# A change to a kernel

A Trainium2 kernel in Tile. Each change is traced through the code before it is run; then its result is given, and at the end why.

## The inputs

From the reference program:

~~~python
D_MODEL = 1024
BATCH = 1
SEQ = 256
DEPTH = 2
HEAD_DIM = 64
A_HEADS = 8
A_KV = 2
B_HEADS = 8
B_KV = 2
C_HEADS = 16
D_FF = 2816
GRID_W = 64
Q_BLOCK = 128
WINDOW = 128
NA_KH = 8
NA_KW = 16
ROPE_THETA = 10000.0
EPS = 1e-6
EVEN_IN = (A_HEADS + 2 * A_KV + B_HEADS + 2 * B_KV) * HEAD_DIM
EVEN_OUT = (A_HEADS + B_HEADS) * HEAD_DIM
ODD_IN = 3 * C_HEADS * HEAD_DIM
ODD_OUT = C_HEADS * HEAD_DIM
NEG_INF = -1e30
kernel_name = "hybrid_axial_window_neighbourhood_encoder"
_drawn_inputs = setup_inputs
def setup_inputs(seed: int = 0) -> dict:
    key = jax.random.key(seed)
    ks = iter(jax.random.split(key, 32))
    f32 = jnp.float32
    n_even = (DEPTH + 1) // 2
    n_odd = DEPTH // 2
    def w(shape, fan_in):
        return jax.random.normal(next(ks), shape, f32) * (fan_in ** -0.5)
    def gain(shape):
        return 1.0 + 0.1 * jax.random.normal(next(ks), shape, f32)
    return {
        "x": jax.random.normal(next(ks), (BATCH, SEQ, D_MODEL), f32),
        "ffn1_norm": gain((DEPTH, D_MODEL)),
        "ffn1_w_gate": w((DEPTH, D_MODEL, D_FF), D_MODEL),
        "ffn1_w_up": w((DEPTH, D_MODEL, D_FF), D_MODEL),
        "ffn1_w_down": w((DEPTH, D_FF, D_MODEL), D_FF),
        "mix_norm": gain((DEPTH, D_MODEL)),
        "ffn2_norm": gain((DEPTH, D_MODEL)),
        "ffn2_w_gate": w((DEPTH, D_MODEL, D_FF), D_MODEL),
        "ffn2_w_up": w((DEPTH, D_MODEL, D_FF), D_MODEL),
        "ffn2_w_down": w((DEPTH, D_FF, D_MODEL), D_FF),
        "even_w_in": w((n_even, D_MODEL, EVEN_IN), D_MODEL),
        "a_q_norm": gain((n_even, HEAD_DIM)),
        "a_k_norm": gain((n_even, HEAD_DIM)),
        "b_sink": 0.5 * jax.random.normal(next(ks), (n_even, B_HEADS), f32),
        "even_w_out": w((n_even, EVEN_OUT, D_MODEL), EVEN_OUT),
        "odd_w_qkv": w((n_odd, D_MODEL, ODD_IN), D_MODEL),
        "c_rel_bias": 0.1 * jax.random.normal(next(ks), (n_odd, C_HEADS, 2 * NA_KH - 1, 2 * NA_KW - 1), f32),
        "odd_w_out": w((n_odd, ODD_OUT, D_MODEL), ODD_OUT),
        "final_norm": gain((D_MODEL,)),
    }
def setup_inputs(seed=0):
    import zlib
    import numpy as np
    out = dict(_drawn_inputs(seed))
    spreads = {}
    factors = {'a_q_norm': 7.02, 'a_k_norm': 7.752, 'b_sink': 42.889, 'c_rel_bias': 3.317}
    for name, (base, spread) in spreads.items():
        noise = np.random.default_rng([zlib.crc32(name.encode()), seed]).standard_normal(out[name].shape)
        drawn = base * np.exp(spread * noise) if base else spread * noise
        out[name] = __import__('jax').numpy.asarray(drawn.astype(out[name].dtype))
    for name, factor in factors.items():
        out[name] = (out[name] * factor).astype(out[name].dtype)
    return out
~~~

## The kernel

This version passes the check below. Parts that the changes do not touch are left out, as marked.

~~~python
from contextlib import ExitStack
import numpy as np
import concourse.bass as bass
import concourse.tile as tile
from concourse import mybir
F32 = mybir.dt.float32
F32R = mybir.dt.float32r
BF16 = mybir.dt.bfloat16
AF = mybir.ActivationFunctionType
ALU = mybir.AluOpType
AX = mybir.AxisListType
PSUM = bass.MemoryType.PSUM
P = 128
T = 256
NT = 2
D = 1024
KD = D // P
FF = 2816
HD = 64
GRID_W = 64
ROWS = T // GRID_W
EPS = 1e-6
THETA = 10000.0
# ... lines 24 to 35 stand in the diff
        inv = f(THETA) ** (-np.arange(0, dim, 2, dtype=f) / f(dim))
        a = pos.astype(f)[:, None] * inv[None, :]
        return np.cos(a), np.sin(a)
    pos = np.arange(T)
    c1, s1 = angles(pos, HD)
# ... lines 41 to 46 left out
    tab = np.stack([ax_c, ax_s, ro_c, ro_s, ro_c * f(SCALE), ro_s * f(SCALE)], 1)
    tab = tab.reshape(NT, P, 6, HD).transpose(1, 0, 2, 3).reshape(P, NT * 6 * HD)
    ident = np.eye(P, dtype=f)
# ... lines 50 to 58 left out
    mats = np.concatenate([ident, far0, far1, near], 1)
# ... lines 60 to 63 left out
class Trunk:
    def __init__(self, ctx, tc, a, out):
        self.ctx, self.tc, self.nc, self.a, self.out = ctx, tc, tc.nc, a, out
        pool = lambda name, bufs, **kw: ctx.enter_context(tc.tile_pool(name=name, bufs=bufs, **kw))
        self.one = pool("one", 1)
# ... lines 69 to 78 stand in the diff
    def bank(self, tag):
        return self.acc.tile([P, 512], F32, tag=tag, name=self.name(tag))
    def t(self, shape, tag, bufs=1, dtype=F32):
        return self.ph.tile(shape, dtype, tag=tag, name=self.name(tag), bufs=bufs)
    def phase(self, body, *args):
        with self.tc.tile_pool(name=self.name("phase"), bufs=1, reuse_waits="tile") as self.ph:
            body(*args)
    def spawn(self, gen, wait=0):
        task = [wait, gen]
        self.tasks.append(task)
        return task
    def step(self, task):
        try:
            task[0] = next(task[1])
# ... lines 93 to 141 stand in the diff
        self.nc.vector.tensor_tensor(lo, src, hi.bitcast(F32), op=ALU.subtract)
    def rstd(self, ss, n, width):
        nc = self.nc
        v = self.two.tile([P, 16], F32, tag="var", name=self.name("var"))
        nc.vector.tensor_scalar(v[:, :n], ss, 1.0 / width, EPS, op0=ALU.mult, op1=ALU.add)
# ... lines 147 to 161 stand in the diff
        hi = self.one.tile([P, 4, P], F32R, tag=f"hT{tt}{half}h", name=self.name("th"))
        lo = self.one.tile([P, 4, P], F32R, tag=f"hT{tt}{half}l", name=self.name("tl"))
        for j in range(4):
            b = half * 4 + j
            nc.tensor.transpose(tb[:, j * P : (j + 1) * P], self.x[tt][:, b * P : (b + 1) * P], self.ident)
        for j in range(4):
            b = half * 4 + j
            g = self.gains[:, i * KD + b : i * KD + b + 1]
            sl = slice(j * P, (j + 1) * P)
            nc.scalar.activation(hi[:, j, :], tb[:, sl], AF.Copy, scale=g)
            nc.vector.scalar_tensor_tensor(
                lo[:, j, :], tb[:, sl], g, hi[:, j, :].bitcast(F32), op0=ALU.mult, op1=ALU.subtract
            )
# ... lines 175 to 186 stand in the diff
        for i in range(n):
            self.nc.tensor.transpose(tb[:, i * P : (i + 1) * P], src[:, i * P : (i + 1) * P], self.ident)
        dest += self.split_psum(tb, n, tag)
        yield from ()
    def split_psum(self, tb, n, tag):
        hi = self.t([P, n, P], f"{tag}h", 1, F32R)
        lo = self.t([P, n, P], f"{tag}l", 1, F32R)
# ... lines 194 to 224 stand in the diff
                nc.vector.scalar_tensor_tensor(
# ... lines 226 to 237 stand in the diff
        Y = [[self.bank(("o", "s", "pj")[tt + i // 2]) for i in range(len(parts[tt]))] for tt in range(NT)]
        def use(f, tt, i):
            while len(gT[tt]) <= f:
# ... lines 241 to 298 stand in the diff
        S = self.bank("s").rearrange("p (h k) -> p h k", h=2)
        for i in range(2):
            (qh, ql), (kh, kl) = qT[b0 + i], kT(b0 + i)
            nc.tensor.matmul(S[:, i, :], qh[sl], kh[sl], start=True, stop=False)
            nc.tensor.matmul(S[:, i, :], qh[sl], kl[sl], start=False, stop=False)
            nc.tensor.matmul(S[:, i, :], ql[sl], kh[sl], start=False, stop=not masked)
            if masked:
# ... lines 306 to 322 stand in the diff
            src = S
            nc.vector.tensor_reduce(m, S, axis=AX.X, op=ALU.max, negate=True)
        else:
            grid = lambda t: t.rearrange("p (m k) -> p m k", k=GRID_W)
            src = self.t([P, 2, T], "p", 4)
# ... lines 328 to 331 left out
            mm = m
            m = self.t([P, 2], "m2", 6)
            nc.vector.tensor_scalar(m, mm, -1.0, None, op0=ALU.mult)
        by = [1.0, 1.0]
        if scale is not None:
            by = scale(tt, b0, s)
            mm = m
# ... lines 339 to 360 stand in the diff
        r = self.t([P, 2], "r", 6)
# ... lines 362 to 368 stand in the diff
        t1 = self.t([P, heads, HD], f"t1_{heads}", 2)
        t2 = self.t([P, heads, HD], f"t2_{heads}", 2)
        def times(o, i, t):
            if r is None:
                nc.vector.tensor_tensor(o, i, t, op=ALU.mult)
            else:
                nc.vector.scalar_tensor_tensor(o, i, r, t, op0=ALU.mult, op1=ALU.mult)
        times(t1, x, b(C))
        for ax in range(axial):
            w = HD // axial
            for half in range(2):
                o = slice(ax * w + half * w // 2, ax * w + (half + 1) * w // 2)
                i = slice(ax * w + (1 - half) * w // 2, ax * w + (2 - half) * w // 2)
                times(t2[:, :, o], x[:, :, i], b(S)[:, :, o])
        if heads == 8:
            view = lambda t: t.rearrange("p (s j) d -> p s j d", s=2)
            for s in range(2):
# ... lines 386 to 400 stand in the diff
            "a": [[self.gtab[:, tt, i, :] for i in range(4)] for tt in range(NT)],
            "b": [[self.tab[:, tt, i, :] for i in (4, 5, 2, 3)] for tt in range(NT)],
        }
# ... lines 404 to 454 stand in the diff
                    self.finish(task)
                return qT[g][tt]
            return self.attend(
# ... lines 458 to 493 stand in the diff
        for h in range(4):
            for j in range(2):
                off = (h0 + h) * 465 + (5 - j) * 31 - 48
                src = bass.AP(rel.tensor, rel.offset + off, [[1, 64], [31, 6], [1, 64]])
                nc.sync.dma_start(bias[64 * j : 64 * j + 64, h, :, :], src)
# ... lines 499 to 536 stand in the diff
                    if rs[tt] is None:
# ... lines 538 to 563 stand in the diff
        sq = self.one.tile([P, 512], F32, tag="sq", name=self.name("sq"))
        nc.scalar.activation(sq[:, : sl.stop - sl.start], x, AF.Square, accum_out=ss)
        nc.vector.tensor_tensor(x, x, self.last_gain[:, sl], op=ALU.mult)
        v = self.two.tile([P, 1], F32, tag="vpart", name=self.name("v"), bufs=4)
        more = EPS if sl.start == 0 else self.v
        nc.vector.tensor_scalar(v, ss, 1.0 / D, more, op0=ALU.mult, op1=ALU.add)
        self.v = v
        if sl.stop == D:
# ... lines 572 to 574 left out
            lo, hi = slice(0, 512), slice(512, 1024)
            nc.scalar.activation(self.x[tt][:, lo], self.x[tt][:, lo], AF.Copy, scale=r)
            nc.vector.tensor_scalar(self.x[tt][:, hi], self.x[tt][:, hi], r, None, op0=ALU.mult)
# ... lines 578 to 610 stand in the diff
        nc.sync.dma_start(self.tab, a["c_tab"].rearrange("p (t i d) -> p t i d", t=NT, i=6))
        m16 = one.tile([P, 3 * P], BF16, tag="m16", name="m16")
        nc.gpsimd.tensor_copy(m16, mats[:, 0 : 3 * P])
        self.ident16 = m16[:, 0:P]
        self.far = [m16[:, P : 2 * P], m16[:, 2 * P : 3 * P]]
        sink = one.tile([P, 8], F32, tag="sink", name="sink")
# ... lines 617 to 624 left out
        for tt in range(NT):
            for i in range(2):
                nc.gpsimd.tensor_tensor(self.gtab[:, tt, 2 * i, :], self.tab[:, tt, 0, :], gq[:, i, :], op=ALU.mult)
                for o in range(0, HD, 16):
                    n = o + 16 if o % 32 == 0 else o - 16
                    nc.gpsimd.tensor_tensor(
                        self.gtab[:, tt, 2 * i + 1, o : o + 16],
                        self.tab[:, tt, 1, o : o + 16],
# ... lines 633 to 647 stand in the diff
    "odd_w_qkv", "c_rel_bias", "odd_w_out", "final_norm",
]
def kernel(**inputs):
    import concourse.bacc as bacc
    from concourse.bass_utils import run_bass_kernel_spmd
# ... lines 653 to 655 left out
    given["c_rel_bias"] = np.ascontiguousarray(given["c_rel_bias"][..., ::-1])
    gains = [inputs[n][l] for l in range(2) for n in ("ffn1_norm", "mix_norm", "ffn2_norm")]
    given["gains"] = np.ascontiguousarray(np.stack(gains).reshape(6 * KD, P).T)
    for n, v in {**given, **constants()}.items():
        arrays[f"in_{n}"] = v
# ... lines 661 to 667 stand in the diff
~~~

## The check

Each version is built for the chip and then run in the instruction-level simulator with its race detector on. The run must end, and the outputs must be finite and agree with the reference within bounds. A version can fail by a data race, a semaphore race, a deadlock, NaN or inf, wrong values, a read of memory that it has not written, or a refusal by the build. The simulator fills memory that was never written with NaN and refuses most reads of bytes that still belong to an earlier tile. Tile gives a tile its slot at its first write; tiles of one tag take their slots in the order in which the code first writes them, while other ready work may be reordered; a deadlock over slots is found when the kernel is built. The race detector takes semaphore waits and drains, with what follows from them, as order. Queue order serves between TensorE's matmuls and transposes, except in the row-tile case below; on another engine it does not order a compute instruction's write after an earlier compute instruction's read, whatever the distance. It also counts as data races, when nothing orders them, two engines on one PSUM bank and 32-partition quadrant, reads included; two matmuls from different row tiles of one tiling mode into one bank and quadrant; and two Pool instructions in which different Q7 cores both read or both write the same 16 partitions, the cores being counted from each operand's start partition. A wait on an engine's compute instruction covers its earlier compute instructions. Most reads of SBUF or PSUM bytes last written under another tensor's name are refused, padding included.

## Change 1, to the kernel above

~~~diff
--- before.py
+++ after.py
@@ -24,12 +24,20 @@
 NEG = -1e30
 SCALE = HD ** -0.5
 FF_CHUNKS = [512, 512, 512, 512, 384, 384]
-UNIT = 2048
-SUB = 1024
+PIECES = 16
+AHEAD = 15
 HELD = 4
-X_WAIT, GLU_WAIT, KEY_WAIT, Q_WAIT, NAT_WAIT = 3, 3, {"a": 6, "b": 4}, 6, 4
+X_WAIT, R_WAIT, GLU_WAIT, NAT_WAIT, ROPE_WAIT = 2, 3, 2, 3, 4
+KA_WAITS = (2, 2)
+QA_WAIT = 3
 EVEN_GAP = {"a": 2, "b": 2}
-ODD_GAP = [4, 4]
+ODD_GAP = [3, 3]
+WARM = 8
+START = (8, 4, 5, 12)
+ORDERED = {mybir.EngineType.PE, mybir.EngineType.Activation, mybir.EngineType.DVE}
+class Piece:
+    def __init__(self, raw, uses, first):
+        self.raw, self.uses, self.first, self.parts = raw, uses, first, None
 def constants():
     f = np.float32
     def angles(pos, dim):
@@ -69,10 +77,11 @@
         self.two = pool("two", 2)
         self.ph = None
         self.raw = pool("raw", 3)
-        self.wp = pool("wp", 8)
+        self.wp = pool("wp", PIECES)
         self.acc = pool("acc", 2, space=PSUM)
         self.n = 0
         self.tasks = []
+        self.units, self.whole, self.queue, self.live = self.plan(), [], [], 0
     def name(self, s):
         self.n += 1
         return f"{s}_{self.n}"
@@ -93,49 +102,106 @@
         except StopIteration:
             self.tasks.remove(task)
             task[1] = None
+    def finish(self, task):
+        while task[1] is not None:
+            self.step(task)
     def tick(self):
         for task in list(self.tasks):
             task[0] -= 1
             if task[0] <= 0 and task[1] is not None:
                 self.step(task)
-    def finish(self, task):
-        while task[1] is not None:
-            self.step(task)
-    def weights(self, pieces, nk, w):
-        nc = self.nc
+        if self.live < AHEAD:
+            self.supply()
+    def plan(self):
+        a = self.a
+        def columns(w2d, spans, units=None):
+            w = sum(n for _, n in spans)
+            k = 0
+            for nk in units or [4, 4]:
+                pieces, o = [], 0
+                for c0, n in spans:
+                    src = w2d[k * P : (k + nk) * P, c0 : c0 + n].rearrange("(k p) n -> p k n", p=P)
+                    pieces.append(((slice(0, P), slice(0, nk), slice(o, o + n)), src))
+                    o += n
+                yield pieces, nk, w, [2]
+                k += nk
+        def ffn(n, l, stage):
+            c0 = 0
+            for w in FF_CHUNKS:
+                first = [1, 1, 2, 4] if stage == 0 and c0 == 0 else None
+                yield from columns(a[n + "_w_gate"][l], [(c0, w)], first)
+                yield from columns(a[n + "_w_up"][l], [(c0, w)])
+                c0 += w
+            for f in range(0, FF // P, 2):
+                src = a[n + "_w_down"][l][f * P : (f + 2) * P, :].rearrange("(k p) n -> p k n", p=P)
+                yield [(slice(0, P), src)], 2, D, [2, 3 if stage == 5 else 2]
+        def even():
+            w_in, w_out = a["even_w_in"][0], a["even_w_out"][0]
+            for spans in ([(512, 256), (1280, 256)], [(768, 512)], [(0, 512)]):
+                yield from columns(w_in, spans)
+            for g in (1, 0):
+                for nh in range(2):
+                    pieces = []
+                    for s in range(2):
+                        r0 = g * 512 + s * 256
+                        src = w_out[r0 : r0 + 256, nh * 512 : nh * 512 + 512].rearrange("(j p) n -> p j n", p=HD)
+                        pieces.append((slice(64 * s, 64 * s + 64), src))
+                    yield pieces, 4, 512, [2]
+        def odd():
+            w_qkv, w_out = a["odd_w_qkv"][0], a["odd_w_out"][0]
+            for g in range(2):
+                for i in (1, 0, 2):
+                    yield from columns(w_qkv, [(i * D + g * 512, 512)])
+            for g in range(2):
+                for nh in range(2):
+                    src = w_out[g * 512 : g * 512 + 512, nh * 512 : nh * 512 + 512].rearrange("(j p) n -> p j n", p=P)
+                    yield [(slice(0, P), src)], 4, 512, [2]
+        yield from ffn("ffn1", 0, 0)
+        yield from even()
+        yield from ffn("ffn2", 0, 2)
+        yield from ffn("ffn1", 1, 3)
+        yield from odd()
+        yield from ffn("ffn2", 1, 5)
+    def load(self):
+        unit = next(self.units, None)
+        if unit is None:
+            return
+        pieces, nk, w, uses = unit
         raw = self.raw.tile([P, nk, w], F32, tag="raw", name=self.name("raw"))
         for sl, src in pieces:
-            nc.sync.dma_start(raw[sl], src)
-        step = max(1, SUB // w)
-        parts = []
-        for k in range(0, nk, step):
-            m = min(step, nk - k)
-            hi = self.wp.tile([P, m, w], F32R, tag="hi", name=self.name("hi"))
-            lo = self.wp.tile([P, m, w], F32R, tag="lo", name=self.name("lo"))
-            nc.scalar.activation(hi, raw[:, k : k + m, :], AF.Copy)
-            nc.vector.tensor_tensor(lo, raw[:, k : k + m, :], hi.bitcast(F32), op=ALU.subtract)
-            parts += [(hi[:, i, :], lo[:, i, :]) for i in range(m)]
-        return parts
-    def columns(self, w2d, spans, unit=UNIT):
-        w = sum(n for _, n in spans)
-        nk = min(KD, unit // w)
-        if KD % nk:
-            nk = KD // 2
-        parts = []
-        for k in range(0, KD, nk):
-            pieces, o = [], 0
-            for c0, n in spans:
-                src = w2d[k * P : (k + nk) * P, c0 : c0 + n].rearrange("(k p) n -> p k n", p=P)
-                pieces.append(((slice(0, P), slice(0, nk), slice(o, o + n)), src))
-                o += n
-            parts += self.weights(pieces, nk, w)
-        return parts
-    def mm(self, ps, lh, w, first, last):
-        (h, l), (wh, wl) = lh, w
+            self.nc.sync.dma_start(raw[sl], src)
+        new = [
+            Piece(raw[:, k, c : min(c + 512, w)], uses[c // 512], k + c == 0) for k in range(nk) for c in range(0, w, 512)
+        ]
+        self.whole += new
+        self.queue += new
+    def supply(self):
+        if not self.whole:
+            return
+        piece = self.whole.pop(0)
+        if piece.first:
+            self.load()
+        w = piece.raw.shape[-1]
+        hi = self.wp.tile([P, w], F32R, tag="hi", name=self.name("hi"))
+        lo = self.wp.tile([P, w], F32R, tag="lo", name=self.name("lo"))
+        self.split(hi, lo, piece.raw)
+        piece.parts = (hi, lo)
+        self.live += 1
+    def take(self, n):
+        while len(self.queue) < n:
+            self.load()
+        got, self.queue = self.queue[:n], self.queue[n:]
+        return got
+    def mm(self, ps, lh, piece, first, last, sl=slice(None)):
+        while piece.parts is None:
+            self.supply()
+        (h, l), (wh, wl) = lh, (t[:, sl] for t in piece.parts)
         mm = self.nc.tensor.matmul
         mm(ps, h, wh, start=first, stop=False)
         mm(ps, h, wl, start=False, stop=False)
         mm(ps, l, wh, start=False, stop=last)
+        piece.uses -= 1
+        self.live -= piece.uses == 0
         self.tick()
     def split(self, hi, lo, src):
         self.nc.scalar.activation(hi, src, AF.Copy)
@@ -147,15 +213,16 @@
         r = self.two.tile([P, 16], F32, tag=f"rstd{n}", name=self.name("rstd"), bufs=4)
         nc.gpsimd.tensor_tensor(r[:, :n], v[:, :n], self.mhalf[:, :n], op=ALU.pow)
         return r
-    def row_rstd(self, tt):
+    def row_rstd(self, tt, dest):
         nc = self.nc
         ss = self.two.tile([P, 2], F32, tag="ss", name=self.name("ss"))
         for i in range(2):
             sq = self.one.tile([P, 512], F32, tag="sq", name=self.name("sq"))
             nc.scalar.activation(sq, self.x[tt][:, i * 512 : i * 512 + 512], AF.Square, accum_out=ss[:, i : i + 1])
+            yield 1
         s = self.two.tile([P, 1], F32, tag="s1", name=self.name("s1"))
         nc.vector.tensor_tensor(s, ss[:, 0:1], ss[:, 1:2], op=ALU.add)
-        return self.rstd(s, 1, D)[:, 0:1]
+        dest[tt] = self.rstd(s, 1, D)[:, 0:1]
     def prepare(self, tt, i, half, dest):
         nc = self.nc
         tb = self.bank("tp")
@@ -175,12 +242,11 @@
         dest += [(hi[:, j, :], lo[:, j, :]) for j in range(4)]
         yield from ()
     def ready(self, tt):
-        for task in self.prep[tt]:
+        for task in self.prep[tt][:2]:
             self.finish(task)
         return self.hT[tt]
     def rstd_of(self, tt):
-        if self.r[tt] is None:
-            self.r[tt] = self.row_rstd(tt)
+        self.finish(self.prep[tt][2])
         return self.r[tt]
     def split_T(self, src, n, tag, dest):
         tb = self.bank("tp")
@@ -194,31 +260,29 @@
         flat = lambda t: t.rearrange("p a b -> p (a b)")
         self.split(flat(hi), flat(lo), tb[:, : n * P])
         return [(hi[:, i, :], lo[:, i, :]) for i in range(n)]
-    def project(self, hT, w, tag):
+    def project(self, hT, pieces, tag):
         ps = self.bank(tag)
-        n = len(w)
+        n = len(pieces)
         for k in range(n):
-            self.mm(ps[:, : w[k][0].shape[-1]], hT[k], w[k], k == 0, k == n - 1)
+            self.mm(ps[:, : pieces[k].raw.shape[-1]], hT[k], pieces[k], k == 0, k == n - 1)
         return ps
     def add_to_x(self, tt, sl, ps, scale):
         self.nc.vector.scalar_tensor_tensor(
             self.x[tt][:, sl], ps, scale, self.x[tt][:, sl], op0=ALU.mult, op1=ALU.add
         )
-    def ffn(self, wg, wu, wd, first):
+    def ffn(self):
         nc = self.nc
         gT = [[], []]
         tasks = [[], []]
-        c0 = 0
         for ci, w in enumerate(FF_CHUNKS):
-            unit = 512 if first and ci == 0 else UNIT
-            G = self.columns(wg, [(c0, w)], unit)
+            G = self.take(KD)
             silu = []
             for tt in range(NT):
                 g = self.project(self.ready(tt), G, "s")
                 s = self.t([P, 512], "silu", 2)
                 nc.scalar.activation(s[:, :w], g[:, :w], AF.Silu, scale=self.rstd_of(tt))
                 silu.append(s)
-            U = self.columns(wu, [(c0, w)])
+            U = self.take(KD)
             for tt in range(NT):
                 u = self.project(self.hT[tt], U, "pj")
                 m = self.t([P, 512], "glu", 2)
@@ -226,12 +290,8 @@
                     m[:, :w], u[:, :w], self.r[tt], silu[tt][:, :w], op0=ALU.mult, op1=ALU.mult
                 )
                 tasks[tt].append(self.spawn(self.split_T(m, w // P, f"g{tt}_{ci}_", gT[tt]), GLU_WAIT))
-            c0 += w
         nf = FF // P
         W = {}
-        def rows(f0):
-            src = wd[f0 * P : (f0 + 2) * P, :].rearrange("(k p) n -> p k n", p=P)
-            W[f0], W[f0 + 1] = self.weights([(slice(0, P), src)], 2, D)
         parts = [[slice(0, 512), slice(512, 1024)] for _ in range(NT)]
         if self.stage == 6:
             parts[1] = [slice(0, 512), slice(512, 768), slice(768, 1024)]
@@ -241,58 +301,56 @@
                 self.finish(tasks[tt].pop(0))
             sl = parts[tt][i]
             ps = Y[tt][i][:, : sl.stop - sl.start]
-            self.mm(ps, gT[tt][f], (W[f][0][:, sl], W[f][1][:, sl]), f == 0, f == nf - 1)
+            at = slice(sl.start % 512, (sl.stop - 1) % 512 + 1)
+            self.mm(ps, gT[tt][f], W[f][sl.start // 512], f == 0, f == nf - 1, at)
             return ps
-        for f in range(0, nf - HELD, 2):
-            rows(f)
-            for j in range(2):
-                for tt in range(NT):
-                    for i in range(len(parts[tt])):
-                        use(f + j, tt, i)
-        for f in range(nf - HELD, nf, 2):
-            rows(f)
+        for f in range(nf - HELD):
+            W[f] = self.take(2)
+            for tt in range(NT):
+                for i in range(len(parts[tt])):
+                    use(f, tt, i)
+        for f in range(nf - HELD, nf):
+            W[f] = self.take(2)
         for tt in range(NT):
             for i, sl in enumerate(parts[tt]):
                 for f in range(nf - HELD, nf):
                     ps = use(f, tt, i)
                 self.add_to_x(tt, sl, ps, 0.5)
                 self.after(tt, sl)
-    def attend(self, qT, kT, v, tag, dest, gap, sink=None, bias=None, scale=None):
+    def attend(self, qT, kT, v, has_v, tag, dest, gap, sink=None, bias=None, scale=None):
         steps = [(tt, b0, s) for tt in range(NT) for b0 in (0, 2) for s in range(2)]
-        S, pT, O = {}, {}, {}
-        def scores(n):
-            if n < len(steps):
-                tt, b0, s = steps[n]
-                S[n] = self.scores(tt, b0, s, qT(tt), kT, sink is not None)
-                S[n] = self.softmax(S[n], tt, b0, s, sink, bias, scale)
-        def weigh(n):
-            tt, b0, _ = steps[n]
-            if b0 == 0:
-                O[tt] = self.bank("o")
-            for i in range(2):
-                for kc in range(2):
-                    for s in range(2):
-                        self.nc.tensor.matmul(
-                            O[tt][64 * s : 64 * s + 64, (b0 + i) * P : (b0 + i + 1) * P],
-                            v(b0 + i, s, kc),
-                            pT[n + s][:, i, kc, :],
-                            start=(kc == 0),
-                            stop=(kc == 1),
-                        )
-            if b0 == 2:
-                dest[tt] = self.split_psum(O[tt], 4, f"{tag}{tt}")
-        scores(0)
-        yield gap
-        scores(1)
-        yield gap
-        for n in range(len(steps)):
-            pT[n] = self.transposed(S[n])
-            scores(n + 2)
+        n = len(steps)
+        p, sums, pT, O = {}, {}, {}, {}
+        for i in range(n + 4):
+            if 0 <= i - 1 < n:
+                self.normalise(p[i - 1], *sums[i - 1])
+            if 0 <= i - 2 < n:
+                pT[i - 2] = self.transposed(p[i - 2])
+            if i < n:
+                tt, b0, s = steps[i]
+                S = self.scores(tt, b0, s, qT(tt), kT, sink is not None)
+                p[i], *sums[i] = self.exps(S, tt, b0, s, sink, bias, scale)
+            if i >= 4 and i % 2 == 0:
+                tt, b0, _ = steps[i - 4]
+                if b0 == 0:
+                    O[tt] = self.bank("o")
+                while not has_v():
+                    yield 1
+                self.weigh(O[tt], b0, v, pT[i - 4], pT[i - 3])
+                if b0 == 2:
+                    dest[tt] = self.split_psum(O[tt], 4, f"{tag}{tt}")
             yield gap
-            if n % 2 == 0 and n > 0:
-                weigh(n - 2)
-        yield gap
-        weigh(len(steps) - 2)
+    def weigh(self, O, b0, v, *pT):
+        for i in range(2):
+            for kc in range(2):
+                for s in range(2):
+                    self.nc.tensor.matmul(
+                        O[64 * s : 64 * s + 64, (b0 + i) * P : (b0 + i + 1) * P],
+                        v(b0 + i, s, kc),
+                        pT[s][:, i, kc, :],
+                        start=(kc == 0),
+                        stop=(kc == 1),
+                    )
     def scores(self, tt, b0, s, qT, kT, masked):
         nc = self.nc
         sl = slice(64 * s, 64 * s + 64)
@@ -306,17 +364,7 @@
                 far = 1 - tt
                 nc.tensor.matmul(S[:, i, far * P : far * P + P], self.ident16, self.far[tt], start=False, stop=True)
         return S
-    def transposed(self, p):
-        nc = self.nc
-        tb = self.bank("tp")
-        for i in range(2):
-            for kc in range(2):
-                o = (i * 2 + kc) * P
-                nc.tensor.transpose(tb[:, o : o + P], p[:, i, kc * P : kc * P + P], self.ident)
-        pt = self.t([P, 2, 2, P], "pt", 4)
-        nc.scalar.activation(pt.rearrange("p a b c -> p (a b c)"), tb, AF.Copy)
-        return pt
-    def softmax(self, S, tt, b0, s, sink, bias, scale):
+    def exps(self, S, tt, b0, s, sink, bias, scale):
         nc = self.nc
         m = self.t([P, 2], "m", 6)
         if bias is None:
@@ -339,22 +387,26 @@
             m = self.t([P, 2], "m2", 6)
             nc.vector.tensor_tensor(m, mm, by, op=ALU.mult)
             by = [by[:, i : i + 1] for i in range(2)]
+        e = None
         if sink is not None:
             sk = sink[:, s * 4 + b0 : s * 4 + b0 + 2]
             es = self.t([P, 2], "es", 6)
             nc.vector.scalar_tensor_tensor(es, sk, -1.0, m, op0=ALU.mult, op1=ALU.min)
             m = es
+            t = self.t([P, 2], "es2", 6)
+            nc.vector.tensor_tensor(t, sk, m, op=ALU.add)
+            e = self.t([P, 2], "es3", 6)
+            nc.scalar.activation(e, t, AF.Exp)
         p = src if bias is not None else self.t([P, 2, T], "p", 4)
         sums = self.t([P, 2], "sums", 6)
         for i in range(2):
             nc.scalar.activation(
                 p[:, i, :], src[:, i, :], AF.Exp, bias=m[:, i : i + 1], scale=by[i], accum_out=sums[:, i : i + 1]
             )
-        if sink is not None:
-            t = self.t([P, 2], "es2", 6)
-            nc.vector.tensor_tensor(t, sk, m, op=ALU.add)
-            e = self.t([P, 2], "es3", 6)
-            nc.scalar.activation(e, t, AF.Exp)
+        return p, sums, e
+    def normalise(self, p, sums, e):
+        nc = self.nc
+        if e is not None:
             tot = self.t([P, 2], "tot", 6)
             nc.vector.tensor_tensor(tot, sums, e, op=ALU.add)
             sums = tot
@@ -362,7 +414,16 @@
         nc.vector.reciprocal(r, sums)
         for i in range(2):
             nc.vector.tensor_scalar(p[:, i, :], p[:, i, :], r[:, i : i + 1], None, op0=ALU.mult)
-        return p
+    def transposed(self, p):
+        nc = self.nc
+        tb = self.bank("tp")
+        for i in range(2):
+            for kc in range(2):
+                o = (i * 2 + kc) * P
+                nc.tensor.transpose(tb[:, o : o + P], p[:, i, kc * P : kc * P + P], self.ident)
+        pt = self.t([P, 2, 2, P], "pt", 4)
+        nc.scalar.activation(pt.rearrange("p a b c -> p (a b c)"), tb, AF.Copy)
+        return pt
     def rope(self, dst, x, heads, axial, C, S, r=None):
         nc = self.nc
         b = lambda t: t.unsqueeze(1).to_broadcast([P, heads, HD])
@@ -386,15 +447,16 @@
                 nc.vector.tensor_tensor(dst[:, :, s, :], view(t1)[:, s], view(t2)[:, s], op=ALU.add)
         else:
             nc.vector.tensor_tensor(dst, t1, t2, op=ALU.add)
-    def head_rstd(self, x, n, r):
-        nc = self.nc
+    def squares(self, x, n, r):
         sq = self.t([P, n, HD], f"sq{n}", 2)
         flat = lambda t: t.rearrange("p a b -> p (a b)")
-        nc.scalar.activation(flat(sq), flat(x), AF.Square, scale=r)
+        self.nc.scalar.activation(flat(sq), flat(x), AF.Square, scale=r)
+        return sq
+    def head_rstd(self, sq, n):
         ss = self.t([P, n], f"ssq{n}", 2)
-        nc.vector.tensor_reduce(ss, sq, axis=AX.X, op=ALU.add)
-        return self.rstd(ss, n, HD)
-    def even(self, w_in, w_out, sink):
+        self.nc.vector.tensor_reduce(ss, sq, axis=AX.X, op=ALU.add)
+        return self.rstd(ss, n, HD)[:, :n]
+    def even(self, sink):
         nc = self.nc
         flat = lambda t: t.rearrange("p a b -> p (a b)")
         tab = {
@@ -404,51 +466,46 @@
         axial = {"a": 2, "b": 1}
         kT = {g: (self.t([P, T], f"kT{g}h", 1, F32R), self.t([P, T], f"kT{g}l", 1, F32R)) for g in "ab"}
         vv = {g: [self.t([P, P], f"v{g}{tt}") for tt in range(NT)] for g in "ab"}
+        qT = {g: [[], []] for g in "ab"}
+        oT = {g: [None, None] for g in "ab"}
+        by = [None, None]
         made = {"a": [], "b": []}
-        def key_T(g, tt, kr):
+        def keys(g, tt, ps, r):
+            o = 256 if g == "b" else 0
+            x = ps[:, o : o + P].rearrange("p (a b) -> p a b", a=2)
+            kr = self.t([P, 2, HD], f"kr{g}", 2)
+            nc.scalar.activation(vv[g][tt], ps[:, o + P : o + 2 * P], AF.Copy, scale=r)
+            if g == "a":
+                sq = self.squares(x, 2, r)
+                yield KA_WAITS[0]
+                n = self.head_rstd(sq, 2)
+                yield KA_WAITS[1]
+                k = self.t([P, 2, HD], "ka", 2)
+                nc.vector.scalar_tensor_tensor(
+                    k, x, r, n.unsqueeze(2).to_broadcast([P, 2, HD]), op0=ALU.mult, op1=ALU.mult
+                )
+                self.rope(kr, k, 2, axial[g], *tab[g][tt][2:])
+            else:
+                self.rope(kr, x, 2, axial[g], *tab[g][tt][2:], r)
+            yield 2
             tb = self.bank("tp")
             nc.tensor.transpose(tb[:, :P], flat(kr), self.ident)
             sl = slice(tt * P, tt * P + P)
             self.split(kT[g][0][:, sl], kT[g][1][:, sl], tb[:, :P])
-            yield from ()
-        W = self.columns(w_in, [(512, 256), (1280, 256)])
-        for tt in range(NT):
-            ps = self.project(self.ready(tt), W, "pj")
-            r = self.rstd_of(tt)
-            for g, o in (("b", 256), ("a", 0)):
-                x = ps[:, o : o + P].rearrange("p (a b) -> p a b", a=2)
-                kr = self.t([P, 2, HD], f"kr{g}", 2)
-                if g == "a":
-                    n = self.head_rstd(x, 2, r)
-                    k = self.t([P, 2, HD], "ka", 2)
-                    nc.vector.scalar_tensor_tensor(
-                        k, x, r, n[:, :2].unsqueeze(2).to_broadcast([P, 2, HD]), op0=ALU.mult, op1=ALU.mult
-                    )
-                    self.rope(kr, k, 2, axial[g], *tab[g][tt][2:])
-                else:
-                    self.rope(kr, x, 2, axial[g], *tab[g][tt][2:], r)
-                nc.scalar.activation(vv[g][tt], ps[:, o + P : o + 2 * P], AF.Copy, scale=r)
-                made[g].append(self.spawn(key_T(g, tt, kr), KEY_WAIT[g]))
-        qT = {g: [[], []] for g in "ab"}
-        by = [None, None]
-        def queries(g, c0, task):
-            W = self.columns(w_in, [(c0, 512)])
-            for tt in range(NT):
-                ps = self.project(self.hT[tt], W, "pj")
-                x = ps.rearrange("p (a b) -> p a b", a=8)
-                r = self.r[tt]
-                qr = self.t([P, 4, 2, HD], "qr", 2)
-                if g == "a":
-                    self.rope(qr, x, 8, axial[g], *tab[g][tt][:2])
-                    n = self.head_rstd(x, 8, r)
-                    by[tt] = self.t([P, 8], f"by{tt}")
-                    nc.vector.tensor_scalar(by[tt], n[:, :8], r, None, op0=ALU.mult)
-                else:
-                    self.rope(qr, x, 8, axial[g], *tab[g][tt][:2], r)
-                made[g].append(
-                    self.spawn(self.split_T(qr.rearrange("p j s d -> p (j s d)"), 4, f"qT{g}{tt}", qT[g][tt]), Q_WAIT)
-                )
-        oT = {g: [None, None] for g in "ab"}
+        def queries(g, tt, ps, r):
+            x = ps.rearrange("p (a b) -> p a b", a=8)
+            qr = self.t([P, 4, 2, HD], "qr", 2)
+            if g == "a":
+                sq = self.squares(x, 8, r)
+                self.rope(qr, x, 8, axial[g], *tab[g][tt][:2])
+                yield QA_WAIT
+                n = self.head_rstd(sq, 8)
+                by[tt] = self.t([P, 8], f"by{tt}")
+                nc.gpsimd.tensor_scalar(by[tt], n, r, 1.0, op0=ALU.mult, op1=ALU.mult)
+            else:
+                self.rope(qr, x, 8, axial[g], *tab[g][tt][:2], r)
+                yield ROPE_WAIT
+            yield from self.split_T(qr.rearrange("p j s d -> p (j s d)"), 4, f"qT{g}{tt}", qT[g][tt])
         def heads(g):
             def q(tt):
                 for task in made[g][: 3 + tt]:
@@ -458,36 +515,44 @@
                 q,
                 lambda b: kT[g],
                 lambda b, s, kc: vv[g][kc][:, s * HD : s * HD + HD],
+                lambda: True,
                 f"oT{g}",
                 oT[g],
                 EVEN_GAP[g],
                 sink=sink if g == "b" else None,
                 scale=(lambda tt, b, s: by[tt][:, s * 4 + b : s * 4 + b + 2]) if g == "a" else None,
             )
-        def rows(g, nh):
-            pieces = []
-            for s in range(2):
-                r0 = "ab".index(g) * 512 + s * 256
-                src = w_out[r0 : r0 + 256, nh * 512 : nh * 512 + 512].rearrange("(j p) n -> p j n", p=HD)
-                pieces.append((slice(64 * s, 64 * s + 64), src))
-            return self.weights(pieces, 4, 512)
-        queries("b", 768, None)
-        tb = self.spawn(heads("b"), 8)
-        queries("a", 0, None)
-        self.finish(tb)
-        ta = self.spawn(heads("a"), 0)
-        self.out_proj([oT["b"], oT["a"]], [tb, ta], lambda i, nh: rows("ba"[i], nh))
-    def out_proj(self, oT, tasks, rows):
+        def both():
+            yield from heads("b")
+            yield from heads("a")
+        W = self.take(KD)
+        for tt in range(NT):
+            ps = self.project(self.ready(tt), W, "pj")
+            for g in "ba":
+                made[g].append(self.spawn(keys(g, tt, ps, self.rstd_of(tt)), 0))
+                self.step(made[g][-1])
+        attention = None
+        for g in "ba":
+            W = self.take(KD)
+            for tt in range(NT):
+                ps = self.project(self.hT[tt], W, "pj")
+                made[g].append(self.spawn(queries(g, tt, ps, self.r[tt]), 0))
+                self.step(made[g][-1])
+                if attention is None:
+                    attention = self.spawn(both(), ROPE_WAIT + 2)
+        self.out_proj([oT["b"], oT["a"]], attention)
+    def out_proj(self, oT, attention):
         for g in range(2):
-            W = [rows(g, nh) for nh in range(2)]
+            W = self.take(8)
             for tt in range(NT):
                 while oT[g][tt] is None:
-                    self.step(tasks[g])
+                    self.step(attention)
                 for nh in range(2):
                     sl = slice(nh * 512, nh * 512 + 512)
-                    self.add_to_x(tt, sl, self.project(oT[g][tt], W[nh], "pj"), 1.0)
+                    self.add_to_x(tt, sl, self.project(oT[g][tt], W[nh * 4 : nh * 4 + 4], "pj"), 1.0)
                     if g == 1:
                         self.after(tt, sl)
+        self.finish(attention)
     def bias_table(self, rel, h0):
         nc = self.nc
         bias = self.t([P, 4, 6, GRID_W], "bias", 3)
@@ -499,38 +564,49 @@
         flat = bias.rearrange("p h m k -> p (h m) k")
         nc.gpsimd.tensor_tensor(flat, flat, self.near.unsqueeze(1).to_broadcast([P, 24, GRID_W]), op=ALU.add)
         return bias
-    def odd(self, w_qkv, rel, w_out):
-        nc = self.nc
-        oT, tasks = [[None, None], [None, None]], []
+    def odd(self, rel):
+        nc = self.nc
+        oT, made, groups = [[None, None], [None, None]], [[], []], []
         rs = [None, None]
+        def natural(i, tt, ps, dst):
+            nat = self.t([P, 512], "nat", 2)
+            nc.scalar.activation(nat, ps, AF.Copy, scale=rs[tt] if i == 0 else self.r[tt])
+            yield NAT_WAIT
+            if i == 0:
+                yield from self.split_T(nat, 4, *dst)
+                return
+            tb = self.bank("tp")
+            for b in range(4):
+                nc.tensor.transpose(tb[:, b * P : (b + 1) * P], nat[:, b * P : (b + 1) * P], self.ident)
+            sl = slice(tt * P, tt * P + P)
+            self.split(dst[0][:, :, sl], dst[1][:, :, sl], tb.rearrange("p (b t) -> p b t", b=4))
+        def heads(g, qT, kT, vv, bias):
+            def q(tt):
+                for task in made[g][: 3 + tt]:
+                    self.finish(task)
+                return qT[tt]
+            return self.attend(
+                q,
+                lambda b: (kT[0][:, b, :], kT[1][:, b, :]),
+                lambda b, s, kc: vv[kc][:, (2 * b + s) * HD : (2 * b + s + 1) * HD],
+                lambda: len(vv) == NT,
+                f"ot{g}_",
+                oT[g],
+                ODD_GAP[g],
+                bias=lambda tt, b, s: bias[b // 2][:, 2 * (b % 2) + s, 2 - 2 * tt : 6 - 2 * tt, ::-1],
+            )
+        def both():
+            yield from groups[0]
+            while len(groups) == 1:
+                yield 1
+            yield from groups[1]
         for g in range(2):
             bias = [self.bias_table(rel, g * 8 + 4 * i) for i in range(2)]
-            qT, made = [[], []], []
+            qT = [[], []]
             kT = [self.t([P, 4, T], f"okT{i}", 2, F32R) for i in range(2)]
-            vv = [self.t([P, 512], f"ov{tt}", 2) for tt in range(NT)]
-            def key_T(tt, nat, kT):
-                tb = self.bank("tp")
-                for b in range(4):
-                    nc.tensor.transpose(tb[:, b * P : (b + 1) * P], nat[:, b * P : (b + 1) * P], self.ident)
-                sl = slice(tt * P, tt * P + P)
-                self.split(kT[0][:, :, sl], kT[1][:, :, sl], tb.rearrange("p (b t) -> p b t", b=4))
-                yield from ()
-            def start(qT, kT, vv, bias, made, g):
-                def q(tt):
-                    for task in made[: 3 + tt]:
-                        self.finish(task)
-                    return qT[tt]
-                return self.attend(
-                    q,
-                    lambda b: (kT[0][:, b, :], kT[1][:, b, :]),
-                    lambda b, s, kc: vv[kc][:, (2 * b + s) * HD : (2 * b + s + 1) * HD],
-                    f"ot{g}_",
-                    oT[g],
-                    ODD_GAP[g],
-                    bias=lambda tt, b, s: bias[b // 2][:, 2 * (b % 2) + s, 2 - 2 * tt : 6 - 2 * tt, ::-1],
-                )
+            vv = []
             for i in (1, 0, 2):
-                W = self.columns(w_qkv, [(i * D + g * 512, 512)])
+                W = self.take(KD)
                 for tt in range(NT):
                     ps = self.project(self.ready(tt), W, "pj")
                     r = self.rstd_of(tt)
@@ -538,26 +614,24 @@
                         rs[tt] = self.t([P, 1], f"rs{tt}")
                         nc.vector.tensor_scalar(rs[tt], r, SCALE, None, op0=ALU.mult)
                     if i == 2:
+                        vv.append(self.t([P, 512], f"ov{tt}", 2))
                         nc.scalar.activation(vv[tt], ps, AF.Copy, scale=r)
                         continue
-                    nat = self.t([P, 512], "nat", 2)
-                    nc.scalar.activation(nat, ps, AF.Copy, scale=rs[tt] if i == 0 else r)
-                    gen = self.split_T(nat, 4, f"oqT{g}{tt}", qT[tt]) if i == 0 else key_T(tt, nat, kT)
-                    made.append(self.spawn(gen, NAT_WAIT))
+                    dst = (f"oqT{g}{tt}", qT[tt]) if i == 0 else kT
+                    made[g].append(self.spawn(natural(i, tt, ps, dst), 0))
+                    self.step(made[g][-1])
                 if i == 0:
-                    if g == 1:
-                        self.finish(tasks[0])
-                    tasks.append(self.spawn(start(qT, kT, vv, bias, made, g), 4))
-        def rows(g, nh):
-            src = w_out[g * 512 : g * 512 + 512, nh * 512 : nh * 512 + 512].rearrange("(j p) n -> p j n", p=P)
-            return self.weights([(slice(0, P), src)], 4, 512)
-        self.out_proj(oT, tasks, rows)
+                    groups.append(heads(g, qT, kT, vv, bias))
+                    if g == 0:
+                        attention = self.spawn(both(), NAT_WAIT + 2)
+        self.out_proj(oT, attention)
     def after(self, tt, sl):
         nc = self.nc
         if self.stage < 6:
-            self.next_prep[tt].append(
-                self.spawn(self.prepare(tt, self.stage, sl.start // 512, self.next_hT[tt]), X_WAIT)
-            )
+            half = sl.start // 512
+            self.next_prep[tt].append(self.spawn(self.prepare(tt, self.stage, half, self.next_hT[tt]), X_WAIT))
+            if half == 1:
+                self.next_prep[tt].append(self.spawn(self.row_rstd(tt, self.next_r), R_WAIT))
             return
         x = self.x[tt][:, sl]
         ss = self.two.tile([P, 1], F32, tag="sspart", name=self.name("ss"), bufs=4)
@@ -578,33 +652,46 @@
             nc.scalar.dma_start(out[:, lo], self.x[tt][:, lo])
             nc.sync.dma_start(out[:, hi], self.x[tt][:, hi])
     def next_stage(self):
-        self.hT, self.prep, self.r = self.next_hT, self.next_prep, [None, None]
-        self.next_hT, self.next_prep = [[], []], [[], []]
+        self.hT, self.prep, self.r = self.next_hT, self.next_prep, self.next_r
+        self.next_hT, self.next_prep, self.next_r = [[], []], [[], []], [None, None]
         self.stage += 1
     def run(self):
         nc, a, one = self.nc, self.a, self.one
+        zeros = one.tile([P, 512], F32, tag="sq", name="zeros")
+        nc.vector.memset(zeros, 0.0)
+        zeros = zeros.bitcast(BF16)[:, 0:512]
+        for _ in range(WARM):
+            nc.tensor.matmul(self.bank("tp"), zeros[:, :P], zeros, start=True, stop=True)
         self.mhalf = one.tile([P, 16], F32, tag="mhalf", name="mhalf")
         nc.gpsimd.memset(self.mhalf, -0.5)
         mats = one.tile([P, 3 * P + GRID_W], F32, tag="mats", name="mats")
         self.ident = mats[:, 0:P]
         self.near = mats[:, 3 * P :]
         self.gains = one.tile([P, 6 * KD], F32, tag="gains", name="gains")
-        nc.sync.dma_start(mats[:, 0:P], a["c_mats"][:, 0:P])
         self.x = [one.tile([P, D], F32, tag=f"x{tt}", name=f"x{tt}") for tt in range(NT)]
         xin = a["x"].rearrange("b s d -> (b s) d")
-        for tt in range(NT):
-            for i in range(2):
-                sl = slice(i * 512, i * 512 + 512)
-                nc.sync.dma_start(self.x[tt][:, sl], xin[tt * P : tt * P + P, sl])
-                if tt == 0 and i == 0:
-                    nc.sync.dma_start(self.gains, a["gains"])
+        def load_x(tt, half):
+            sl = slice(half * 512, half * 512 + 512)
+            nc.sync.dma_start(self.x[tt][:, sl], xin[tt * P : tt * P + P, sl])
+        nc.sync.dma_start(mats[:, 0:P], a["c_mats"][:, 0:P])
+        load_x(0, 0)
+        nc.sync.dma_start(self.gains, a["gains"])
+        load_x(0, 1)
+        self.load()
+        self.load()
+        load_x(1, 0)
+        load_x(1, 1)
         self.stage = 0
-        self.next_hT, self.next_prep = [[], []], [[], []]
+        self.next_hT, self.next_prep, self.next_r = [[], []], [[], []], [None, None]
         for tt in range(NT):
             for half in range(2):
                 self.after(tt, slice(half * 512, half * 512 + 512))
         self.next_stage()
-        self.phase(self.ffn, a["ffn1_w_gate"][0], a["ffn1_w_up"][0], a["ffn1_w_down"][0], True)
+        for half in range(2):
+            self.finish(self.prep[0][half])
+            self.supply()
+        self.prep[0][2][0], self.prep[1][0][0], self.prep[1][1][0], self.prep[1][2][0] = START
+        self.phase(self.ffn)
         self.next_stage()
         nc.sync.dma_start(mats[:, P:], a["c_mats"][:, P:])
         self.tab = one.tile([P, NT, 6, HD], F32, tag="tab", name="tab")
@@ -633,15 +720,15 @@
                         gq[:, i, n : n + 16],
                         op=ALU.mult,
                     )
-        self.phase(self.even, a["even_w_in"][0], a["even_w_out"][0], sink)
+        self.phase(self.even, sink)
         self.next_stage()
-        self.phase(self.ffn, a["ffn2_w_gate"][0], a["ffn2_w_up"][0], a["ffn2_w_down"][0], False)
+        self.phase(self.ffn)
         self.next_stage()
-        self.phase(self.ffn, a["ffn1_w_gate"][1], a["ffn1_w_up"][1], a["ffn1_w_down"][1], False)
+        self.phase(self.ffn)
         self.next_stage()
-        self.phase(self.odd, a["odd_w_qkv"][0], a["c_rel_bias"][0], a["odd_w_out"][0])
+        self.phase(self.odd, a["c_rel_bias"][0])
         self.next_stage()
-        self.phase(self.ffn, a["ffn2_w_gate"][1], a["ffn2_w_up"][1], a["ffn2_w_down"][1], False)
+        self.phase(self.ffn)
 _INS = [
     "x", "ffn1_w_gate", "ffn1_w_up", "ffn1_w_down", "ffn2_w_gate", "ffn2_w_up", "ffn2_w_down",
     "even_w_in", "a_q_norm", "a_k_norm", "b_sink", "even_w_out",
@@ -661,7 +748,7 @@
         args[n] = nc.dram_tensor(f"in_{n}", v.shape, mybir.dt.from_np(v.dtype), kind="ExternalInput").ap()
     out = nc.dram_tensor("out_0", (1, T, D), F32, kind="ExternalOutput").ap()
     with tile.TileContext(nc, schedule_with_timeline_sim=True) as tc, ExitStack() as ctx:
-        ctx.enter_context(tc.manual_schedule(engines={mybir.EngineType.PE}))
+        ctx.enter_context(tc.manual_schedule(engines=ORDERED))
         Trunk(ctx, tc, args, out).run()
     r = run_bass_kernel_spmd(nc, [arrays], core_ids=[0])
     return r.results[0]["out_0"]
~~~

### Trace

1. Hunks in order.
 - Constants: `PIECES = 16`, `AHEAD = 15`, new waits, and `ORDERED` = PE, Activation, DVE.
 - Pools: `wp` goes to 16 buffers. `tick` calls `supply` below 15 live pieces.
 - Weights: `plan`, `load`, `supply` and `take` replace `weights` and `columns`. `mm` takes a `Piece`.
 - Row statistics: `row_rstd` becomes a generator (tags `ss`, `sq`, `s1`, `rstd1`).
 - `ffn`: pieces come from `take`, and `at` slices the down pieces.
 - Attention: split into `exps`, `normalise`, `transposed` and `weigh` (tags `p`, `pt`, banks `s`, `tp`, `o`).
 - `even`: `keys` and `queries` become generators holding a `pj` bank. `by` moves to Pool.
 - `odd`: `natural` generators, `vv` a growing list.
 - `run`: eight warm matmuls on `zeros` (tag `sq`), a new load order, and START waits.
 - `manual_schedule` now covers three engines.

2. Plan order against take order. Gate chunk 0 uses nk 1, 1, 2, 4, which is 8 pieces; other chunks use 4+4. Down units of two f give pieces (f,0), (f,1), (f+1,0), (f+1,1), and `take(2)` matches `W[f][sl.start // 512]`. Even: spans K/V, then 768, then 0, and `for g in "ba"` takes the same order. Its w_out runs g=1 then 0, with nh outer, matching `W[nh * 4 : nh * 4 + 4]` and `[oT["b"], oT["a"]]`. Odd: i in (1, 0, 2) on both sides. Totals are consumed exactly, so `take` never spins on an exhausted generator.

3. Use counts. Each column piece is read for tt 0 and 1, so `[2]` is right. In the last ffn `self.stage` is 6 (0, then six `next_stage` calls), and `parts[1]` has three slices. Piece 1 is then read by tt0 once and tt1 twice, which is 3, given by `3 if stage == 5`. For 768:1024, `at` is 256:512; for 512:768, 0:256; for 512:1024, 0:512. The values hold.

4. Can `wp` need a 17th slot before a release, now that three engines keep code order? `tick` supplies only at live ≤ 14, giving at most 15. `mm` supplies without a test, but only when its own piece has no parts, so every live piece is older. Those number at most 8 in a G set, an out_proj set, or the four held f. `self.live -= piece.uses == 0` runs after the last matmul is written and before the next supply, so a freed slot's readers precede the new write in code. This closes. Space: formerly 8 × 4096 × 2 = 65536 bytes, now 16 × 2048 × 2 = 65536.

5. Raw slots. `supply` calls `self.load()` before splitting the first piece. Does a load waiting for a slot block the split that frees it? The load is a sync DMA, outside `ORDERED`; the splits sit on Activation and DVE and, of the loads, need only an earlier unit's DMA. Raw tiles are written in code order, so unit n+3 waits for unit n's splits and those never wait for n+3. No cycle.

6. `pj` held across yields. `keys("a")` reads `x` again after 2+2 ticks. Project tt0 fills one bank, tt1 the other, with 8 ticks. Task a/tt0 does its last read at tick 4 of tt1's project, before the third project writes slot 0 again. Task a/tt1 reads during the third project, before the fourth. `queries` reads `ps` fully before its yield, and so do `natural` and key b. Every reader precedes the next owner in code.

7. Other banks. Each `tp` use but the warm matmuls' allocates, fills and evacuates without a yield. `s` is read by `exps` directly after `scores`. `o` has one tile open per tt, written at i=4 and split at i=6 for tt 0, and at i=8 and i=10 for tt 1. Y in the last ffn takes one `pj`, after all U projections. An Activation read beside a DVE read of one bank (`vv` copy and rope) lies within one tensor, whose same-bank accesses Tile serialises.

8. Attention pipeline, n=8. i=0: exps 0. i=1: normalise 0, exps 1. i=2: normalise 1, transpose 0, exps 2. i=4: transpose 2, exps 4, weigh 0 and 1. i=11: nothing but a gap; i=10: weigh 6 and 7, with pT[7] made at i=9. `p` has at most 3 alive of 4, `pt` at most 3 of 4, and the small tags 6. `normalise` precedes `transposed` for each step. `e` depends only on `sk` and `m`, so its earlier place keeps the value.

9. Missing tasks in `q(tt)`? Even attention starts at tick 6 after b/tt0; `made["b"][:3]` is keys 0, keys 1, query 0. Step i=4 comes at tick 14, after b/tt1 was appended at tick 8. Heads a starts near tick 30 or through `out_proj`, after both a queries (tick 24). Odd spawns after all four tasks exist, and group 1 waits on `while len(groups) == 1`. `has_v` turns true at the append, but the `vv` copy follows with no `mm` between, so attention cannot slip in. `by` is written by the task finished in `q`, before `scale` reads it.

10. Tiles kept over waits. `nat` (2) waits 3 ticks, `qr` (2) 3 or 4, `glu` (2) 2, against 8 ticks per project. `bias` has 3 slots: group 1's second table waits for reads by group 0 at step 5. Its first writers are sync DMAs and then Pool, both unordered, and no group 0 instruction on an ordered engine needs that table. No deadlock.

11. `row_rstd` and hT. `next_r` is captured as the list that `next_stage` makes `self.r`. `prep[tt]` is half 0, half 1, rstd, matching `[:2]` and `[2]`. `rstd_of` finishes it before any later `add_to_x` changes x. Four `rstd1` slots cover two stages. hT tiles with one buffer are rewritten only after the stage's last projection that reads hT. START indexes existing tasks.

12. `zeros` is memset in full on DVE under its own name and read as bf16 zeros, both operands in SBUF, output 128×512 fp32 in one bank. The next `sq` tile is written after the PE readers release it. The `tp` tiles are overwritten by transposes on the same PE queue, full height, so no row-tile conflict. `nc.gpsimd.tensor_scalar(by[tt], n, r, 1.0, ...)` touches SBUF only, as GpSimd must since the Trainium skill's PSUM page bars it from PSUM; all start at partition 0.

13. Generator re-entry: attention finishes made tasks, which call neither `mm` nor `tick`, so no running generator is stepped again. `finish(attention)` closes it before the phase pool ends.

14. Nothing found fails. The riskiest new access is key a's late read of the `pj` bank under strict order, closed by `yield KA_WAITS[1]` falling inside the next project's 8 ticks. The remaining doubt is slot order under three ordered engines, where every release examined but that of the `bias` slot lies earlier in code. The forecast is a pass.

Verdict before the run: it passes the check (chance of passing: 85 in 100).

### Result

The version passed the check.

## Why change 1 passed

A near version read memory that it had not written, or went out of bounds:

~~~text
RuntimeError: Attempt to read data for sbuf tensor ov1_1829_7228 (id: 1619) accessed memory that's potentially conflicting with
  - g0_4_h_1517_5971 (line 91, 
~~~

From that version to this one:

~~~diff
--- before.py
+++ after.py
@@ -318,5 +318,5 @@
                 self.add_to_x(tt, sl, ps, 0.5)
                 self.after(tt, sl)
-    def attend(self, qT, kT, v, tag, dest, gap, sink=None, bias=None, scale=None):
+    def attend(self, qT, kT, v, has_v, tag, dest, gap, sink=None, bias=None, scale=None):
         steps = [(tt, b0, s) for tt in range(NT) for b0 in (0, 2) for s in range(2)]
         n = len(steps)
@@ -335,4 +335,6 @@
                 if b0 == 0:
                     O[tt] = self.bank("o")
+                while not has_v():
+                    yield 1
                 self.weigh(O[tt], b0, v, pT[i - 4], pT[i - 3])
                 if b0 == 2:
@@ -514,4 +516,5 @@
                 lambda b: kT[g],
                 lambda b, s, kc: vv[g][kc][:, s * HD : s * HD + HD],
+                lambda: True,
                 f"oT{g}",
                 oT[g],
@@ -587,4 +590,5 @@
                 lambda b: (kT[0][:, b, :], kT[1][:, b, :]),
                 lambda b, s, kc: vv[kc][:, (2 * b + s) * HD : (2 * b + s + 1) * HD],
+                lambda: len(vv) == NT,
                 f"ot{g}_",
                 oT[g],
@@ -601,5 +605,5 @@
             qT = [[], []]
             kT = [self.t([P, 4, T], f"okT{i}", 2, F32R) for i in range(2)]
-            vv = [self.t([P, 512], f"ov{tt}", 2) for tt in range(NT)]
+            vv = []
             for i in (1, 0, 2):
                 W = self.take(KD)
@@ -611,4 +615,5 @@
                         nc.vector.tensor_scalar(rs[tt], r, SCALE, None, op0=ALU.mult)
                     if i == 2:
+                        vv.append(self.t([P, 512], f"ov{tt}", 2))
                         nc.scalar.activation(vv[tt], ps, AF.Copy, scale=r)
                         continue
~~~

The closest place is attention group 1 in `odd`, where `weigh` reads `vv[1]`.

Counting ticks from the end of group 0's query projections, attention starts at 5 and steps every 3. Group 0 reaches i=4 at tick 17, one tick after the second V copy is written (16). Its generator asks for group 1 from tick 41, but `groups.append` for group 1 comes only after tick 48. Group 1's i=0 therefore runs at tick 49 and i=4 at tick 61. The copy into `vv[1]` is written only after tick 64.

`while not has_v(): yield 1` with `lambda: len(vv) == NT` holds `weigh` back. The second `vv.append` and its copy stand together with no `mm` between them, so the next tick, 65, finds both tiles written.

The near version made both tiles up front and had no wait. Its matmul read `ov1` before the code wrote it, so no write-to-read dependency existed. The message names `ov1_1829_7228` over bytes of `g0_4_h`, a tile of an earlier feed-forward phase. That it is group 1's `ov1` follows from the tick count, since the message prints no group. The deciding rule comes from the code and the message: a tile must be written in code before its first reader.

On a chip. No chip run of this version is shown, and a pass in the simulator leaves that open.

The trace in hindsight. The forecast was right. Step 9 decided it: the append and the `vv` copy have no `mm` between them, so attention cannot slip in. It did not count group 1's ticks (i=4 at 61, copy after 64), so it never showed that the wait is needed there and not in group 0 (17 against 16). Step 14 ranked key a's `pj` read as riskiest; that read closes at tick 4 of 8. The pass settles for this version the open doubt about slot order under three ordered engines, and the bias-slot wait of step 10.

To carry over. When interleaved generators are paced by tick counts, count the ticks for every group, and check that each tile a generator reads has its write earlier in code, or a wait on a condition that becomes true together with that write.
